# A change to a kernel

A Trainium2 kernel in Tile for eight cores. Each change is traced through the code before it is run; then its result is given, and at the end why.

## The inputs

From the reference program:

~~~python
D_MODEL = 1024
BATCH = 1
SEQ = 1024
DEPTH = 1
CHUNK = 64
EPS = 1e-6
RWKV_HEAD = 64
RWKV_HEADS = 8
RWKV_WIDTH = RWKV_HEADS * RWKV_HEAD
DECAY_LORA = 64
ICLR_LORA = 64
GATE_LORA = 128
GN_EPS = 64e-5
MLSTM_HEADS = 4
MLSTM_DK = 64
MLSTM_DV = 128
MLSTM_QK = MLSTM_HEADS * MLSTM_DK
MLSTM_WIDTH = MLSTM_HEADS * MLSTM_DV
CONV_WIDTH = 4
GATE_SOFTCAP = 15.0
MIX_WIDTH = RWKV_WIDTH + MLSTM_WIDTH
RWKV_COLS = 3 * RWKV_WIDTH + DECAY_LORA + ICLR_LORA + GATE_LORA
MLSTM_COLS = 2 * MLSTM_QK + 2 * MLSTM_WIDTH + 2 * MLSTM_HEADS
IN_COLS = RWKV_COLS + MLSTM_COLS
N_GROUPS = 4
EXPERTS_PER_GROUP = 8
N_EXPERTS = N_GROUPS * EXPERTS_PER_GROUP
TOP_K = 2
D_EXPERT = 256
kernel_name = 'hybrid_rwkv7_mlstm_hmoe_block'
~~~

The reference program's inputs, by name, type and shape, before any split over the cores:

~~~text
x: bfloat16 [1, 1024, 1024]
c: bfloat16 [1, 1024]
ada_w: bfloat16 [1, 1024, 6144]
ada_b: bfloat16 [1, 6144]
mix_norm_w: bfloat16 [1, 1024]
w_in: bfloat16 [1, 1024, 3336]
rwkv_mu: bfloat16 [1, 1792]
rwkv_w0: bfloat16 [1, 512]
rwkv_w_up: bfloat16 [1, 64, 512]
rwkv_a0: bfloat16 [1, 512]
rwkv_a_up: bfloat16 [1, 64, 512]
rwkv_g_up: bfloat16 [1, 128, 512]
rwkv_k_k: bfloat16 [1, 512]
rwkv_k_a: bfloat16 [1, 512]
rwkv_r_k: bfloat16 [1, 8, 64]
rwkv_gn_w: bfloat16 [1, 512]
rwkv_gn_b: bfloat16 [1, 512]
mlstm_conv_w: bfloat16 [1, 4, 512]
mlstm_conv_b: bfloat16 [1, 512]
mlstm_i_b: bfloat16 [1, 4]
mlstm_f_b: bfloat16 [1, 4]
mlstm_hn_w: bfloat16 [1, 512]
w_out: bfloat16 [1, 1024, 1024]
ffn_norm_w: bfloat16 [1, 1024]
moe_w_group: bfloat16 [1, 1024, 4]
moe_b_group: bfloat16 [1, 4]
moe_w_router: bfloat16 [1, 1024, 32]
moe_b_router: bfloat16 [1, 32]
moe_w_gate: bfloat16 [1, 32, 1024, 256]
moe_w_up: bfloat16 [1, 32, 1024, 256]
moe_w_down: bfloat16 [1, 32, 256, 1024]
final_norm_w: bfloat16 [1024]
~~~

## The kernel

This version passes the check below. Parts that the changes do not touch are left out, as marked.

~~~python
import concourse.bass as bass
from concourse import mybir
F32 = mybir.dt.float32
BF = mybir.dt.bfloat16
I32 = mybir.dt.uint32
FH = mybir.dt.float16
ALU = mybir.AluOpType
AF = mybir.ActivationFunctionType
AX = mybir.AxisListType
ALL = ("core_a", "core_b", "hbm")
GROUPS = [list(range(8))]
DECAY_C = 0.6065306597126334
# ... lines 13 to 39 left out
def kernel(tc, ins, outs):
# ... lines 41 to 44 left out
    V, A, G, T, SP = nc.vector, nc.scalar, nc.gpsimd, nc.tensor, nc.sync
# ... lines 46 to 49 left out
    with tc.sbuf_pool(name="const", bufs=1) as cp, tc.sbuf_pool(name="mid", bufs=1) as mp, \
            tc.psum_pool(name="ps", bufs=7) as pp, \
            tc.psum_pool(name="pf", bufs=1) as pfp, \
            tc.tile_pool(name="dram", bufs=1, space=bass.MemoryType.DRAM) as dp:
        def ps(dt=F32, n=512):
            return pp.tile([128, n], dt, name="psb", tag="psb")
        pfill = pfp.tile([128, 512], F32, name="pfill", tag="pfill")
        def fill(n):
            for _ in range(n):
                T.matmul(pfill[:], lhsT=onesb[:], rhs=rmask[:], start=True, stop=True)
# ... lines 60 to 69 left out
        A.activation(out=warm[:, 1:2], in_=warm[:, 0:1], func=AF.Tanh)
# ... lines 71 to 79 left out
        A.dma_start(out=xt[:], in_=ins["x"][0, bass.ds(pid * 128, 128), :])
        for i, n in enumerate(("mix_norm_w", "ffn_norm_w")):
            A.dma_start(out=prA[8 * i:8 + 8 * i, :], in_=rows(ins[n][0]))
        A.dma_start(out=prA[16:22, :], in_=rows(ins["ada_b"][0]))
# ... lines 84 to 93 left out
        for i, n in enumerate(("rwkv_w0", "rwkv_a0", "rwkv_k_k", "rwkv_k_a")):
            SP.dma_start(out=prow[3 + i:4 + i, 0:64], in_=ins[n][0].unsqueeze(0))
        SP.dma_start(out=prow[7:8, 0:64], in_=ins["rwkv_r_k"][0])
        for i, n in enumerate(("rwkv_gn_w", "rwkv_gn_b", "mlstm_hn_w")):
            SP.dma_start(out=prow[8 + i:9 + i, 0:64], in_=ins[n][0].unsqueeze(0))
# ... lines 99 to 104 left out
        SP.dma_start(out=ifb_b[:, 0:1], in_=ins["mlstm_i_b"][0, bass.ds(hid, 1)].unsqueeze(0).to_broadcast([8, 1]))
        SP.dma_start(out=ifb_b[:, 1:2], in_=ins["mlstm_f_b"][0, bass.ds(hid, 1)].unsqueeze(0).to_broadcast([8, 1]))
# ... lines 107 to 118 left out
        G.affine_select(out=ident[:], in_=ident[:], pattern=[[-1, 128]], compare_op=ALU.not_equal,
                        fill=1.0, base=0, channel_multiplier=1)
        identb = ct([128, 128], BF, "identb")
        V.tensor_copy(out=identb[:], in_=ident[:])
# ... lines 123 to 131 left out
        G.affine_select(out=mstr[:, 0, :], in_=bdo[:], pattern=[[1, 128]], compare_op=ALU.is_gt,
                        fill=0.0, base=0, channel_multiplier=-1)
        G.affine_select(out=mstr[:, 1, :], in_=bdo[:], pattern=[[1, 128]], compare_op=ALU.is_ge,
                        fill=0.0, base=0, channel_multiplier=-1)
# ... lines 136 to 138 left out
        V.tensor_copy(out=ident16[:], in_=ident[:])
# ... lines 140 to 142 left out
        for li, b in enumerate(levs):
# ... lines 144 to 146 left out
            G.affine_select(out=v[:, :, 1, :], in_=o[:, :, 1, :], pattern=[[-2 * b, n2], [0, b]],
                            compare_op=ALU.is_ge, fill=0.0, base=0, channel_multiplier=1)
            G.affine_select(out=v[:, :, 1, :], in_=v[:, :, 1, :], pattern=[[2 * b, n2], [0, b]],
                            compare_op=ALU.is_ge, fill=0.0, base=b - 1, channel_multiplier=-1)
        cneg = ct([128, 4, 128], BF, "cneg")
        G.memset(cneg[:], 0.0)
        G.affine_select(out=cneg[:], in_=cneg[:], pattern=[[0, 4], [1, 128]], compare_op=ALU.is_ge,
                        fill=-1e30, base=0, channel_multiplier=-1)
        selb = ct([72, 8, 128], BF, "selb")
        G.memset(selb[:], 0.0)
        for i in range(3):
            G.affine_select(out=selb[32 * i:32 * i + 8], in_=selb[32 * i:32 * i + 8], pattern=[[-1, 8], [0, 128]],
                            compare_op=ALU.not_equal, fill=1.0, base=0, channel_multiplier=1)
# ... lines 160 to 162 left out
        id64 = ct([128, 64], F32, "id64")
        for q in range(2):
            V.tensor_copy(out=id64[64 * q:64 * q + 64, :], in_=ident[64 * q:64 * q + 64, 64 * q:64 * q + 64])
# ... lines 166 to 168 left out
        G.affine_select(out=utri[:], in_=onesb[:], pattern=[[1, 128]], compare_op=ALU.is_gt, fill=0.0, base=0,
                        channel_multiplier=-1)
        iot = ct([128, 128], FH, "iot")
        G.iota(out=iot[:], pattern=[[1, 128]], base=0, channel_multiplier=0, allow_small_or_imprecise_dtypes=True)
        tid = ct([128, 8], F32, "tid")
        G.iota(out=tid[:], pattern=[[128, 8]], base=0, channel_multiplier=1, allow_small_or_imprecise_dtypes=True)
        spare = ct([128, 1], F32, "spare")
        G.iota(out=spare[:], pattern=[[0, 1]], base=1024, channel_multiplier=1, allow_small_or_imprecise_dtypes=True)
# ... lines 177 to 180 left out
        def rstd_of(src, tagp, n, eps, width, mp=None):
            junk = ct([128, 1024], F32, "sqj", mp)
            ss = ct([128, 1], F32, tagp + "ss")
            A.activation(out=junk[:, 0:width], in_=src, func=AF.Square, accum_out=ss[:])
# ... lines 185 to 188 left out
        def x_T(R):
            pt = pp.tile([128, 1024], BF, name="psb", tag="psb")
# ... lines 191 to 197 left out
            else:
                A.copy(out=dst, in_=pv)
        pA = pp.tile([128, 64], BF, name="psb", tag="psb")
        T.transpose(pA[:, 0:8], prC[:], identb[0:8, 0:8])
        cc = ct([128, 8], F32, "cc")
        V.tensor_copy(out=cc[:], in_=pA[:, 0:8])
        sg = ct([128, 8], F32, "sg")
        A.activation(out=sg[:], in_=cc[:], func=AF.Tanh, scale=0.5)
        sc = ct([128, 8], F32, "sc")
        V.tensor_scalar(out=sg[:], in0=sg[:], scalar1=0.5, scalar2=0.5, op0=ALU.mult, op1=ALU.add)
        V.tensor_mul(out=sc[:], in0=sg[:], in1=cc[:])
        def split3(dst, src, tagp):
            V.tensor_copy(out=dst[:, :, 0], in_=src)
            d1 = ct([128, 8], F32, tagp + "d1")
            V.tensor_tensor(out=d1[:], in0=src, in1=dst[:, :, 0], op=ALU.subtract)
            V.tensor_copy(out=dst[:, :, 1], in_=d1[:])
            V.tensor_tensor(out=dst[:, :, 2], in0=d1[:], in1=dst[:, :, 1], op=ALU.subtract)
# ... lines 215 to 218 left out
        pA = pp.tile([128, 64], BF, name="psb", tag="psb")
        T.transpose(pA[:, 0:22], prA[:], identb[0:22, 0:22])
        pcA = ct([128, 22], F32, "pcA")
        V.tensor_copy(out=pcA[:], in_=pA[:, 0:22])
# ... lines 223 to 231 left out
        v8 = lambda c0: wrows[:, c0:c0 + 512].rearrange("p (s f) -> p s f", s=8)
        wse = wsend[:].rearrange("p (h two) f -> p h two f", two=2)
        V.tensor_copy(out=wsend[:, :, 0:64], in_=v8(0))
        V.tensor_copy(out=wsend[:, :, 64:128], in_=v8(512))
        A.copy(out=wsend[:, :, 128:192], in_=v8(1024))
        A.copy(out=wsend[:, :, 192:256], in_=v8(RW + 1024))
        h4 = lambda c0, n: wrows[:, c0:c0 + 4 * n].rearrange("p (h f) -> p h f", h=4)
# ... lines 239 to 244 left out
        A.copy(out=wse[:, :, 0, 384:512], in_=vm4)
        V.tensor_copy(out=wse[:, :, 1, 384:448], in_=vm4[:, :, 64:128])
        modm = ct([128, 7], F32, "modm")
        V.tensor_reduce(out=modm[:, 0:6], in_=pmv.rearrange("p h i c -> p i h c"), axis=AX.XY, op=ALU.add)
        V.tensor_tensor(out=modm[:, 0:6], in0=modm[:, 0:6], in1=pcA[:, 16:22], op=ALU.add)
        V.tensor_copy(out=modm[:, 6:7], in_=r1[:])
        mod = ct([128, 8, 7], F32, "mod")
        exchange(tc, mod[:], modm[:], repeat="R p f -> S p R f")
        V.tensor_copy(out=wse[:, :, 1, 448:512], in_=vm4[:, :, 0:64])
        wrecv = ct([128, 8, 514], BF, "wrecv", ap_)
        exchange(tc, wrecv[:], wsend[:], stream="b", rearrange="R p S f -> S p R f")
# ... lines 256 to 260 left out
        SP.dma_start(out=brow[:, 0:4], in_=ins["moe_b_group"][0:1, :].to_broadcast([128, 4]))
        SP.dma_start(out=brow[:, 4:36], in_=ins["moe_b_router"][0:1, :].to_broadcast([128, 32]))
        fwb = ct([128, 1024], BF, "fwb")
        SP.dma_start(out=fwb[:], in_=ins["final_norm_w"][:].unsqueeze(0).to_broadcast([128, 1024]))
# ... lines 265 to 269 left out
        V.tensor_scalar(out=dg[:, 0, :], in0=ident[:], scalar1=r1[:], scalar2=None, op0=ALU.mult)
        pt = ps()
        T.matmul(pt[:, 0:128], lhsT=ones[:], rhs=dg[:, 0, :], start=True, stop=True)
        A.copy(out=rbo[:], in_=pt[:, 0:128])
# ... lines 274 to 276 left out
        V.tensor_copy(out=modt[:].rearrange("p (r f) -> p r f", r=8), in_=mod[:, :, 0:6])
        modf = modt[:]
        aT = ct([128, 2, 8], F32, "aT")
        for i, off in ((0, 8), (1, 32)):
            V.scalar_tensor_tensor(out=aT[:, i, :], in0=modf[:, off:off + 8], scalar=1.0, in1=pcA[:, 8 * i:8 + 8 * i],
                                   op0=ALU.add, op1=ALU.mult)
        sh3 = ct([128, 8, 3], BF, "sh3")
# ... lines 284 to 300 stand in the diff
            st, sp_ = j == 0, j == 7
            T.matmul(pbB[0:3, 256:512], lhsT=sh3[:, j, :], rhs=wl[:, j, :], start=st, stop=sp_)
        pbA = ps()
        for j in range(8):
            st, sp_ = j == 0, j == 7
            T.matmul(pbA[0:3, 0:384], lhsT=sh3[:, j, :], rhs=wrecv[:, j, 0:384], start=st, stop=sp_)
        pbC = ps()
        for j in range(8):
            st, sp_ = j == 0, j == 7
            T.matmul(pbC[0:3, 0:130], lhsT=sh3[:, j, :], rhs=wrecv[:, j, 384:514], start=st, stop=sp_)
        brl = ct([3, 256], F32, "brl", ae_)
        V.tensor_copy(out=brl[:], in_=pbB[0:3, 256:512])
# ... lines 313 to 316 left out
        A.copy(out=brw[:, 0:384], in_=pbA[0:3, 0:384])
        A.copy(out=brw[:, 384:514], in_=pbC[0:3, 0:130])
        lb = ct([128, 2], F32, "lb")
        V.tensor_copy(out=lb[:], in_=pbc[:, 0:2])
        lsend = ct([128, 2, 128], F32, "lsend", ae_)
        split_w(wrecv, 0, 0, 128)
        for i in range(2):
            p_ = ps()
            for j in range(8):
                for (w_, st, sp_) in ((whi, j == 0, False), (wlo, False, j == 7)):
# ... lines 327 to 344 left out
        def proj(c0, hh):
            p_ = ps()
            for j in range(8):
                for (w_, st, sp_) in ((whi, j == 0, False), (wlo, False, j == 7)):
                    T.matmul(p_[:], lhsT=w_[:, j, c0:c0 + 128], rhs=xT[:, j, 512 * hh:512 * hh + 512], start=st, stop=sp_)
# ... lines 350 to 364 left out
        def proj_qk():
# ... lines 366 to 370 left out
            V.tensor_copy(out=qraw[:, 0:3], in_=nfb[:, 4:5].to_broadcast([128, 3]))
        def proj_vm():
            for R in range(8):
                p_ = ps()
                for j in range(8):
                    for (w_, st, sp_) in ((whi, j == 0, False), (wlo, False, j == 7)):
# ... lines 377 to 380 left out
        def misc_a():
# ... lines 382 to 384 left out
            G.dma_start(out=part[:, :].rearrange("(r p) f -> p r f", p=128), in_=zb[:].unsqueeze(1).to_broadcast([128, 9, 1024]))
# ... lines 386 to 392 left out
        def misc_b():
            mrw = ct([128, 4, 8], F32, "mrw")
            V.tensor_copy(out=mrw[:, 0, :], in_=modf[:, 16:24])
            V.tensor_copy(out=mrw[:, 1, :], in_=aT[:, 1, :])
            V.tensor_copy(out=mrw[:, 2, :], in_=modf[:, 24:32])
            V.tensor_copy(out=mrw[:, 3, :], in_=modf[:, 40:48])
            pmr = ps()
            T.transpose(pmr[0:32, 0:128], mrw[:].rearrange("p a j -> p (a j)"), ident[:])
            mrt = ct([32, 128], F32, "mrt", mp)
            A.copy(out=mrt[:], in_=pmr[0:32, 0:128])
            mdr = dp.tile([4, 1024], F32, name="mdr")
            SP.dma_start(out=mdr[:, :].rearrange("a (j p) -> (a j) p", p=128), in_=mrt[:])
            return mrw, mdr
        def late_rows():
            gm = mp.tile([128, 2, 1024], F32, name="rowgm", tag="lrecv")
            shr = mp.tile([128, 1024], F32, name="rowsh", tag="oraw")
            gfr = mp.tile([128, 1024], F32, name="rowgf", tag="qraw")
            SP.dma_start(out=gm[:], in_=mdr[0:2, :].unsqueeze(0).to_broadcast([128, 2, 1024]))
            SP.dma_start(out=shr[:], in_=mdr[2:3, :].to_broadcast([128, 1024]))
            SP.dma_start(out=gfr[:], in_=mdr[3:4, :].to_broadcast([128, 1024]))
            return gm, shr, gfr
        def router_w():
# ... lines 415 to 417 left out
            G.tensor_tensor(out=wra[:], in0=wr32[:], in1=aT[:, 1, :].unsqueeze(2).to_broadcast([128, 8, 36]), op=ALU.mult)
            return wr32, wra
        def router_rows(wr32):
            pl = ps()
            for j in range(8):
                T.matmul(pl[:, 0:36], lhsT=mrw[:, 2, j:j + 1].to_broadcast([128, 128]), rhs=wr32[:, j, :],
# ... lines 424 to 426 left out
        mx = tc.sbuf_pool(name="mix", bufs=1, reuse_waits="tile")
# ... lines 428 to 430 left out
        SHARE = {"PTe": "at", "Pe": "bt", "Qe": "kt", "Qh": "bh", "P2": "kh", "Q2": "sq", "RHS": "lw", "SA": "lg", "DT32": "qsg", "UW": "shtmpf", "qtm": "shtmpf", "rkp": "sq", "PT": "sig", "WM": "cs",
                 "X": "csp", "D": "rn", "DT": "kkn", "AT16": "eGm", "yr": "eG", "kw": "kr", "yc0": "rr", "yc1": "km"}
# ... lines 433 to 435 left out
        S_ = {}
        def shift(t, i, name):
            o = xt_([128, 512], name)
            tm = pools[-1].tile([128, 512], F32, name="shtmp", tag="shtmp", bufs=2)
            A.activation(out=tm[:], in_=t[:, 1:513], func=AF.Identity, scale=om(i), bias=fb[:, i:i + 1])
            V.scalar_tensor_tensor(out=o[:], in0=t[:, 0:512], scalar=col(i), in1=tm[:], op0=ALU.mult, op1=ALU.add)
            return o
        def shift_full(src, i, name):
            o = xt_([128, 8, 128], name)
            tmp = xt_([128, 8, 128], "shtmpf")
            A.activation(out=tmp[:], in_=src, func=AF.Identity, scale=om(i))
            V.scalar_tensor_tensor(out=o[:, :, 1:128], in0=src[:, :, 0:127], scalar=col(i), in1=tmp[:, :, 1:128],
                                   op0=ALU.mult, op1=ALU.add)
            V.scalar_tensor_tensor(out=o[:, 1:8, 0], in0=src[:, 0:7, 127], scalar=col(i), in1=tmp[:, 1:8, 0],
# ... lines 450 to 454 left out
        idb = ident[:].unsqueeze(1).to_broadcast([128, 8, 128])
        id16b = ident16[:].unsqueeze(1).to_broadcast([128, 8, 128])
        def rw_prep():
# ... lines 458 to 468 left out
            kr = shift(pad["k"], 1, "kr")
            sq = xt_([128, 512], "sq")
            A.activation(out=sq[:], in_=kr[:], func=AF.Square, scale=k_k)
            sig = xt_([128, 512], "sig")
            A.activation(out=sig[:], in_=pw[:], func=AF.Tanh, bias=w0h, scale=0.5)
            V.tensor_scalar(out=sig[:], in0=sig[:], scalar1=0.5, scalar2=0.5, op0=ALU.mult, op1=ALU.add)
            at = xt_([128, 512], "at")
            A.activation(out=at[:], in_=pa[:], func=AF.Tanh, bias=a0h, scale=0.5)
            rr = shift(pad["r"], 0, "rr")
            yield
            pn = ps()
# ... lines 480 to 485 stand in the diff
            V.tensor_tensor(out=csp[:], in0=cs[:], in1=sig[:], op=ALU.subtract)
            km = xt_([128, 512], "km")
            V.tensor_scalar(out=km[:], in0=at[:], scalar1=kah, scalar2=kao[:], op0=ALU.mult, op1=ALU.add)
            V.tensor_mul(out=km[:], in0=km[:], in1=kr[:])
            rkp = xt_([128, 512], "rkp")
            V.scalar_tensor_tensor(out=rkp[:], in0=rr[:], scalar=r_k, in1=km[:], op0=ALU.mult, op1=ALU.mult)
            S_.update(locals())
            yield
            pb = ps()
            T.matmul(pb[:], lhsT=bdo[:], rhs=rkp[:], start=True, stop=True)
            yield
            vr = shift(pad["v"], 2, "vr")
            bon = xt_([128, 512], "bon")
            V.tensor_tensor(out=bon[:], in0=vr[:], in1=pb[:], op=ALU.mult)
# ... lines 500 to 509 stand in the diff
            A.activation(out=eGm[:], in_=cs[:], func=AF.Exp, scale=DECAY_C)
            A.activation(out=csp[:], in_=csp[:], func=AF.Exp, scale=-DECAY_C)
            eG = xt_([128, 512], "eG")
            A.activation(out=eG[:], in_=cs[:], func=AF.Exp, scale=-DECAY_C)
            KR = xt_([128, 4, 2, 128], "KR")
            bt = xt_([128, 512], "bt")
            V.scalar_tensor_tensor(out=bt[:], in0=at[:], scalar=1.0, in1=kkn[:], op0=ALU.add, op1=ALU.mult)
            V.scalar_tensor_tensor(out=bt[:], in0=bt[:], scalar=0.5, in1=eGm[:], op0=ALU.mult, op1=ALU.mult)
            V.tensor_tensor(out=KR[:, :, 0, :], in0=v4(kkn), in1=v4(csp), op=ALU.mult)
            V.tensor_tensor(out=KR[:, :, 1, :], in0=v4(rr), in1=v4(eG), op=ALU.mult)
            kt = xt_([128, 512], "kt")
            V.tensor_mul(out=kt[:], in0=km[:], in1=eGm[:])
            gC = c8(eG)[:, :, 63:64].to_broadcast([128, 8, 64])
# ... lines 523 to 525 left out
            G.tensor_tensor(out=c8(kh), in0=c8(kt), in1=gC, op=ALU.mult)
            S_.update(locals())
            yield
            eC = xt_([128, 8], "eC")
            for q in range(2):
                for hf in range(2):
                    V.tensor_copy(out=eC[64 * q:64 * q + 64, 4 * hf:4 * hf + 4], in_=c8(eG)[64 * hf:64 * hf + 64, q::2, 63])
            eCe = xt_([128, 8], "eCe")
# ... lines 534 to 543 stand in the diff
        def rw_main():
            KR, bt, kt, bh, kh, vr = (S_[n] for n in ("KR", "bt", "kt", "bh", "kh", "vr"))
            AT = xt_([128, 8, 2, 128], "AT")
            AK = xt_([128, 8, 2, 128], "AK")
            TM = xt_([128, 8, 4, 64], "TM")
            AT16 = xt_([128, 8, 128], "AT16", FH)
            for k in range(4):
                pr2, pt2 = [ps(), ps()], [ps(), ps()]
                HF = [slice(0, 64), slice(64, 128)]
                C_ = slice(128 * k, 128 * k + 128)
                for i, src in enumerate((bt, kt)):
                    for hf in range(2):
                        P_ = HF[hf]
                        T.matmul(pr2[hf][:, 256 * i:256 * i + 256], lhsT=src[P_, C_],
                                 rhs=KR[P_, k, :, :].rearrange("p a t -> p (a t)"), start=True, stop=True)
                for i in range(4):
                    for hf in range(2):
                        P_ = HF[hf]
                        srct = (KR[P_, k, 0, :], bh[P_, C_], kh[P_, C_], vr[P_, C_])[i]
                        T.transpose(pt2[hf][:, 64 * i:64 * i + 64], srct, ident[P_, P_])
                for hf in range(2):
                    b = 4 * hf + k
                    V.tensor_tensor(out=AT[:, b], in0=pr2[hf][:, 0:256].rearrange("p (a t) -> p a t", a=2), in1=mstr[:], op=ALU.mult)
# ... lines 567 to 574 stand in the diff
            X = xt_([128, 8, 128], "X", FH)
            DT32 = xt_([128, 8, 128], "DT32")
            lmb = lambda lv: ltm[:, lv, :].unsqueeze(1).to_broadcast([128, 8, 128])
            V.tensor_tensor(out=DT[:], in0=AT16[:], in1=lmb(0), op=ALU.mult)
            V.tensor_tensor(out=DT[:], in0=DT[:], in1=id16b, op=ALU.add)
            V.tensor_tensor(out=LT[:], in0=AT16[:], in1=lmb(1), op=ALU.mult)
            fl = lambda t, q: t[:, 4 * q:4 * q + 4].rearrange("p b t -> p (b t)")
            pd0 = pp.tile([128, 1024], FH, name="psb", tag="psb")
            for b in range(8):
                T.transpose(pd0[:, 128 * b:128 * b + 128], DT[:, b], ident16[:])
            A.copy(out=fl(D, 0), in_=pd0[:, 0:512])
            V.tensor_copy(out=fl(D, 1), in_=pd0[:, 512:1024])
            yield
            RHS = xt_([128, 8, 128], "RHS")
            p1 = ps()
            for lv in range(1, 6):
                b_ = levs[lv]
                half = lambda t, h: t.rearrange("p (k h b) -> p k h b", h=2, b=b_)[:, :, h, :]
# ... lines 593 to 599 stand in the diff
                for q in range(2):
                    bs = range(4 * q, 4 * q + 4)
                    px = ps()
                    for i, b in enumerate(bs):
                        T.matmul(px[:, 128 * i:128 * i + 128], lhsT=LT[:, b], rhs=D[:, b], start=True, stop=True)
                    A.copy(out=fl(X, q), in_=px[:])
                if lv < 5:
# ... lines 607 to 614 stand in the diff
                for q in range(2):
                    bs = range(4 * q, 4 * q + 4)
                    pd = ps()
                    pv = lambda c0: pd[:, c0:c0 + 256].rearrange("p (a k b) -> p a k b", a=4, b=b_)
                    if lv < 5:
                        for i, b in enumerate(bs):
                            T.matmul(pd[:, 64 * i:64 * i + 64], lhsT=DT[:, b], rhs=half(X[:, b], 0), start=True, stop=True)
                    for i, b in enumerate(bs):
                        T.matmul(pd[:, 256 + 64 * i:320 + 64 * i], lhsT=X[:, b], rhs=half(DT[:, b], 1), start=True, stop=True)
                    if lv < 5:
                        V.tensor_tensor(out=halfq(D, q, 0), in0=halfq(D, q, 0), in1=pv(0), op=ALU.add)
                    V.tensor_tensor(out=halfq(DT if lv < 5 else DT32, q, 1), in0=halfq(DT, q, 1), in1=pv(256), op=ALU.add)
                if lv < 5:
                    LT = LTn
# ... lines 629 to 631 left out
            UW = xt_([128, 8, 128], "UW")
            for q in range(2):
# ... lines 634 to 637 left out
                A.copy(out=fl(SA, q), in_=px[:])
            yield
            for q in range(2):
                bs = range(4 * q, 4 * q + 4)
                px = ps()
                for i, b in enumerate(bs):
                    T.matmul(px[:, 128 * i:128 * i + 128], lhsT=AT[:, b, 0, :], rhs=SA[:, b], start=True, stop=True)
                V.tensor_tensor(out=fl(RS, q), in0=fl(RHS, q), in1=px[:], op=ALU.subtract)
# ... lines 646 to 653 left out
            WM = xt_([128, 4, 128], "WM")
# ... lines 655 to 664 left out
            dE, dEe = S_["dE"], S_["dEe"]
# ... lines 666 to 676 left out
            V.tensor_tensor(out=Pe[O_], in0=dEe[O_], in1=b3(pe_)[O_], op=ALU.add)
            V.tensor_tensor(out=PT[O_], in0=dE[O_], in1=b3(po_)[O_], op=ALU.add)
            A.copy(out=Qe[O_], in_=b3(pq_)[O_])
            for q in range(2):
                h_, s_ = slice(64 * q, 64 * q + 64), slice(4 * q, 4 * q + 4)
                V.tensor_tensor(out=PTe[h_, s_], in0=dEe[h_, s_], in1=b3(pr_)[h_, s_], op=ALU.add)
            p3 = ps()
            for b in range(8):
                k = b % 4
                T.matmul(p3[hr(b), 128 * k:128 * k + 128], lhsT=UW[:, b, 64:128], rhs=AT[:, b, 1, :],
# ... lines 687 to 692 left out
            for q in range(2):
                h_, s_ = slice(64 * q, 64 * q + 64), slice(4 * q, 4 * q + 4)
                A.copy(out=P2[h_, s_], in_=b3(p2a)[h_, s_])
                V.tensor_copy(out=Q2[h_, s_], in_=b3(p2b)[h_, s_])
            A.copy(out=Qh[0:64, 0:4], in_=Qe[O_, 0:4])
            A.copy(out=Qh[64:128, 4:8], in_=Qe[O_, 4:8])
            S_.update(locals())
            yield
        def rw_chain():
            WM, P2, Q2, PTe, Qh, hr, AT, AK, UW, TM, KR, p3 = (S_[n] for n in ("WM", "P2", "Q2", "PTe", "Qh", "hr", "AT", "AK", "UW", "TM", "KR", "p3"))
# ... lines 703 to 707 left out
            S_.update(locals())
            for q in range(2):
                po = ps()
                h_ = hr(4 * q)
                for b in range(4 * q, 4 * q + 4):
# ... lines 713 to 720 left out
                    T.matmul(yo, lhsT=AT[:, b, 1, :], rhs=UW[:, b, 0:64], start=(b % 4 == 0), stop=False)
# ... lines 722 to 742 left out
        def rs_all():
            mv, msc = S_["mv"], S_["msc"]
# ... lines 745 to 754 left out
            S_["grs"] = t[:, 3, 0:8]
        def ml_prep():
            qk = xt_([128, 1024], "qk")
            A.activation(out=qk[:], in_=qraw[:, 3:1027], func=AF.Identity, scale=cvw[:, 3:4], bias=cvb[:, 1:2])
            qsg = xt_([128, 1024], "qsg")
            qtm = xt_([128, 1024], "qtm")
            for d in (1, 2, 3):
                tm = (qsg, qtm, qsg)[d - 1]
                A.activation(out=tm[:], in_=qraw[:, 3 - d:1027 - d], func=AF.Copy, scale=cvw[:, 3 - d:4 - d])
                G.tensor_tensor(out=qk[:], in0=qk[:], in1=tm[:], op=ALU.add)
                yield
            A.activation(out=qtm[:], in_=qk[:], func=AF.Tanh, scale=0.5)
            G.tensor_tensor(out=qtm[:], in0=qtm[:], in1=qk[:], op=ALU.mult)
            yield
            G.tensor_tensor(out=qk[:], in0=qtm[:], in1=qk[:], op=ALU.add)
            yield
            q8 = qk[0:64, :].rearrange("p (c t) -> p c t", t=128)
            kq = xt_([64, 8, 128], "kq")
            A.copy(out=kq[:].rearrange("p c t -> p (c t)"), in_=qk[64:128])
            S_["q8"], S_["kq"] = q8, kq
            yield
        def ml_gates():
# ... lines 777 to 780 left out
            for g_ in range(2):
                A.activation(out=gates[:, g_, :], in_=gp[0:8, 128 * g_:128 * g_ + 128], func=AF.Tanh,
                             scale=1.0 / 15.0, bias=ifb[:, g_:g_ + 1])
            V.memset(VG[:, :, 128:129], 1.0)
            lf = xt_([8, 128], "lf")
            A.activation(out=lf[:], in_=gates[:, 1, :], func=AF.Exp, scale=-15.0)
            S_["gates"], S_["lf"] = gates, lf
        def ml_osg():
            osg = S_["osg"] = xt_([128, 1024], "osg")
            A.activation(out=osg[64:128], in_=oraw[64:128, :], func=AF.Tanh, bias=fbh[64:128, :], scale=0.5)
            G.tensor_scalar(out=osg[64:128], in0=osg[64:128], scalar1=1.0, scalar2=None, op0=ALU.add)
        def ml_ln():
            lf = S_["lf"]
            A.activation(out=lf[:], in_=lf[:], func=AF.Ln, bias=1.0)
        def ml_gt():
            lg = shift_full(lrecv[:, :, 1, :], 12, "lg")
            lgf = S_["lgf"] = lg[:].rearrange("p r t -> p (r t)")
            A.activation(out=lgf, in_=lgf, func=AF.Tanh, scale=0.5)
            G.tensor_scalar(out=lgf, in0=lgf, scalar1=0.5, scalar2=0.5, op0=ALU.mult, op1=ALU.add)
            for _ in range(4):
                yield
            pgt = ps()
            for hf in range(2):
                T.matmul(pgt[64 * hf:64 * hf + 64, :], lhsT=gu[:], rhs=S_["lgf"][:, 512 * hf:512 * hf + 512], start=True, stop=True)
            gt = S_["gt"] = xt_([128, 512], "gt")
            A.copy(out=gt[:], in_=pgt[:])
            yield
        def ml_main():
            gates = S_["gates"]
            li = xt_([8, 128], "li")
            V.tensor_scalar(out=li[:], in0=gates[:, 0, :], scalar1=15.0, scalar2=None, op0=ALU.mult)
            lf = S_["lf"]
# ... lines 813 to 828 left out
            V.tensor_tensor(out=cwr[:], in0=cwr[:], in1=grow[:, 3, :], op=ALU.subtract)
# ... lines 830 to 843 left out
            V.scalar_tensor_tensor(out=gq[:, 0, :], in0=gb[:, 0, :], scalar=-LN32, in1=mrow[:], op0=ALU.add, op1=ALU.subtract)
            V.tensor_tensor(out=gq[:, 4, :], in0=li[:], in1=gb[:, 0, :], op=ALU.subtract)
            yield
            V.tensor_scalar(out=gq[:, 1, :], in0=gq[:, 4, :], scalar1=gb[:, 0, 127:128], scalar2=m0c[:, 1:2],
                            op0=ALU.add, op1=ALU.subtract)
            V.tensor_scalar(out=gq[:, 2, :], in0=mrow[:], scalar1=-1.0, scalar2=None, op0=ALU.mult)
            V.tensor_scalar(out=gq[:, 3, :], in0=gq[:, 0, :], scalar1=m0c[:, 0:1], scalar2=None, op0=ALU.add)
            yield
            g2 = xt_([8, 2, 128], "g2")
            V.tensor_copy(out=g2[:, 0, :], in_=gq[:, 0, :])
# ... lines 854 to 859 stand in the diff
            grx = xt_([72, 8, 128], "grx", BF)
            V.tensor_tensor(out=grx[:], in0=selb[:], in1=gp3[:, 0, :].unsqueeze(1).to_broadcast([72, 8, 128]), op=ALU.mult)
            pq = ps()
            for i in range(3):
                T.transpose(pq[:, 8 * i:8 * i + 8], gq[:, 1 + i, :], ident[0:8, 0:8])
            gT = xt_([128, 3, 8], "gT")
            A.activation(out=gT[:].rearrange("p a c -> p (a c)"), in_=pq[:, 0:24], func=AF.Exp)
# ... lines 867 to 875 left out
            q8, kq = S_["q8"], S_["kq"]
# ... lines 877 to 880 left out
            V.tensor_tensor(out=kw[:], in0=pk[:].rearrange("p (c k) -> p c k", k=64),
                            in1=gT[:, 0, :].unsqueeze(2).to_broadcast([128, 8, 64]), op=ALU.mult)
# ... lines 883 to 900 left out
            def outp(c):
# ... lines 902 to 904 left out
                A.copy(out=num[:, c, :], in_=p5[:, 0:129])
# ... lines 906 to 908 left out
            S_["num"], S_["msc"] = num, msc
# ... lines 910 to 925 left out
        def weave(*gens):
            gens = list(gens)
            while gens:
                for g in list(gens):
                    try:
                        next(g)
                    except StopIteration:
                        gens.remove(g)
        def chain(g1, g2, n):
            yield from g1
            for _ in range(n):
                yield next(g2, None)
        def run(g, n=100):
            for _ in range(n):
                next(g, None)
        rp, pvo, pvm, pqk, rp2 = rw_prep(), proj_vo(), proj_vm(), proj_qk(), rw_prep2()
# ... lines 942 to 949 left out
            for q in range(4):
                T.matmul(prb[hh][:, 128 * q:128 * q + 128], lhsT=ones[:], rhs=dg[:, 4 * hh + q, :], start=True, stop=True)
        for hh in range(2):
            A.copy(out=rb[:, 512 * hh:512 * hh + 512], in_=prb[hh][:])
        fb = ct([128, 5], F32, "fb")
        V.tensor_copy(out=fb[:], in_=pbf[:, 0:5])
        nfb = ct([128, 5], F32, "nfb")
# ... lines 957 to 963 stand in the diff
        T.transpose(pP[:, 0:18], prow[:], identb[0:18, 0:18])
        pcol = ct([128, 18], F32, "pcol")
        V.tensor_copy(out=pcol[:], in_=pP[:, 0:18])
        pom = ct([128, 18], F32, "pom")
        V.tensor_scalar(out=pom[:], in0=pcol[:], scalar1=-1.0, scalar2=1.0, op0=ALU.mult, op1=ALU.add)
        col = lambda i: pcol[:, i:i + 1]
        om = lambda i: pom[:, i:i + 1]
# ... lines 971 to 973 left out
        V.tensor_scalar(out=ph[:], in0=pcol[:], scalar1=0.5, scalar2=None, op0=ALU.mult)
        w0h, a0h, kah, hnh = (ph[:, i:i + 1] for i in (3, 4, 6, 10))
        kao = ct([128, 1], F32, "kao")
        V.tensor_scalar(out=kao[:], in0=kah, scalar1=-1.0, scalar2=1.0, op0=ALU.mult, op1=ALU.add)
        ifb = ct([8, 2], F32, "ifb")
        V.tensor_scalar(out=ifb[:], in0=ifb_b[:], scalar1=1.0 / 15.0, scalar2=None, op0=ALU.mult)
        wa = ct([128, 64], F32, "wa")
        V.tensor_copy(out=wa[:], in_=wa_b[:])
        gu = ct([128, 64], F32, "gu")
        V.tensor_copy(out=gu[:], in_=gu_b[:])
        cvb = ct([128, 2], F32, "cvb")
        V.tensor_reduce(out=cvb[:, 0:1], in_=cvw[:, 0:4], axis=AX.X, op=ALU.add)
        V.scalar_tensor_tensor(out=cvb[:, 1:2], in0=cvb[:, 0:1], scalar=fb[:, 4:5], in1=cvw[:, 4:5], op0=ALU.mult, op1=ALU.add)
        fbh = ct([128, 1], F32, "fbh")
        V.tensor_scalar(out=fbh[:], in0=fb[:, 3:4], scalar1=0.5, scalar2=None, op0=ALU.mult)
        prk.append(proj(0, 1))
        fold(prk[0], 0, pad["r"], 0)
        fold(prk[0], 64, pad["k"], 0)
        run(rp, 1)
        fold(prk[1], 0, pad["r"], 1)
# ... lines 994 to 1039 stand in the diff
        A.activation(out=warm[:, 1:2], in_=ones[0:1, 0:1], func=AF.Sqrt)
# ... lines 1041 to 1046 stand in the diff
            grs = S_["grs"]
            osv = osg[:].rearrange("p (b t) -> p b t", t=128)
            P_ = slice(64 * q, 64 * q + 64)
            p1 = ps()
            for k in range(4):
                b = 4 * q + k
                yn = pools[-1].tile([128, 128], F32, name="yn", tag="yn", bufs=6)
                V.tensor_scalar(out=yn[:, 0:64], in0=yb[q][:, 64 * k:64 * k + 64], scalar1=mv[:, b, 0:1], scalar2=grs[:, b:b + 1],
                                op0=ALU.subtract, op1=ALU.mult)
                A.activation(out=yn[:, 64:128], in_=num[:, b, 0:64], func=AF.Copy, scale=msc[:, 5, b:b + 1])
                T.transpose(p1[:, 128 * k:128 * k + 128], yn[:], ident[:])
            return p1
        def assemble2(q, p1):
            gt, bon, osg = (S_[n] for n in ("gt", "bon", "osg"))
# ... lines 1061 to 1064 left out
            A.activation(out=yc[:], in_=p1[0:64, :], func=AF.Identity, scale=gn_w[0:64, :], bias=gn_b[0:64, :])
# ... lines 1066 to 1070 left out
        for _ in range(8):
            next(rch, None)
            next(mlg, None)
        run(mlg)
        run(rch)
        rs_all()
        fill(6)
# ... lines 1078 to 1093 left out
        fill(6)
        for h in range(2):
            r_ = slice(4 * h, 4 * h + 4)
            A.copy(out=yhi[:, r_], in_=yrecv[:, r_])
            V.tensor_tensor(out=ylo[:, r_], in0=yrecv[:, r_], in1=yhi[:, r_], op=ALU.subtract)
        V.tensor_copy(out=wgu[0:1, 0:2, 0, 0:1], in_=yrecv[0:1, 0:2, 0:1])
        V.tensor_copy(out=wgu[0:1, 0:2, 0, 256:257], in_=yrecv[0:1, 0:2, 0:1])
        V.tensor_copy(out=wdn[0:1, 0:2, 0, 0:1], in_=yrecv[0:1, 0:2, 0:1])
# ... lines 1102 to 1118 left out
        for hh in range(2):
            sl = slice(512 * hh, 512 * hh + 512)
            V.tensor_tensor(out=xm[:, sl], in0=rowgm[:, 0, sl], in1=pws[hh][:], op=ALU.mult)
# ... lines 1122 to 1127 left out
            A.copy(out=xmT[:, 4 * hh + 2:4 * hh + 4].rearrange("p j t -> p (j t)"), in_=pt[:, 256:512])
        lrow = ct([128, 36], F32, "lrow")
        V.tensor_tensor(out=lrow[:], in0=plr[:, 0:36], in1=brow[:], op=ALU.add)
# ... lines 1131 to 1136 left out
        V.tensor_tensor(out=xa[:], in0=xm[:], in1=rowgm[:, 1, :], op=ALU.mult)
# ... lines 1138 to 1141 left out
        V.scalar_tensor_tensor(out=lgt[:], in0=pl[:, 0:36], scalar=r2, in1=lrow[:], op0=ALU.mult, op1=ALU.add)
        htok = ct([128, 1024], BF, "htok", lp_)
        V.scalar_tensor_tensor(out=htok[:], in0=xa[:], scalar=r2, in1=shr[:], op0=ALU.mult, op1=ALU.add)
# ... lines 1145 to 1147 left out
        V.tensor_reduce(out=gmx[:, 0:1], in_=lgt[:, 0:4], axis=AX.X, op=ALU.max)
        V.tensor_scalar(out=gmx[:, 1:2], in0=gmx[:, 0:1], scalar1=-1.0, scalar2=None, op0=ALU.mult)
        gex = ct([128, 4], F32, "gex")
        A.activation(out=gex[:], in_=lgt[:, 0:4], func=AF.Exp, bias=gmx[:, 1:2], accum_out=gmx[:, 2:3])
        V.reciprocal(out=gmx[:, 3:4], in_=gmx[:, 2:3])
        goh = ct([128, 4], F32, "goh")
        V.tensor_scalar(out=goh[:], in0=lgt[:, 0:4], scalar1=gmx[:, 0:1], scalar2=None, op0=ALU.is_equal)
        gcum = ct([128, 4], F32, "gcum")
        V.tensor_tensor_scan(out=gcum[:], data0=ones[:, 0:4], data1=goh[:], initial=0.0, op0=ALU.mult, op1=ALU.add)
        V.tensor_scalar(out=gcum[:], in0=gcum[:], scalar1=1.0, scalar2=None, op0=ALU.is_equal)
        V.tensor_mul(out=goh[:], in0=goh[:], in1=gcum[:])
        el = ct([128, 4, 8], F32, "el")
        V.tensor_tensor(out=el[:], in0=lgt[:, 4:36].rearrange("p (g e) -> p g e", g=4),
                        in1=goh[:].unsqueeze(2).to_broadcast([128, 4, 8]), op=ALU.mult)
        selt = ct([128, 8], F32, "selt")
        V.tensor_reduce(out=selt[:], in_=el[:].rearrange("p g e -> p e g"), axis=AX.X, op=ALU.add)
        top = ct([128, 8], F32, "top")
        V.max(out=top[:], in_=selt[:])
# ... lines 1166 to 1168 left out
        V.tensor_scalar(out=oh[:, 0, :], in0=selt[:], scalar1=top[:, 0:1], scalar2=None, op0=ALU.is_equal)
        V.tensor_tensor_scan(out=cum[:], data0=ones[:, 0:8], data1=oh[:, 0, :], initial=0.0, op0=ALU.mult, op1=ALU.add)
        V.scalar_tensor_tensor(out=oh[:, 0, :], in0=cum[:], scalar=1.0, in1=oh[:, 0, :], op0=ALU.is_equal, op1=ALU.mult)
        V.tensor_scalar(out=rest[:], in0=oh[:, 0, :], scalar1=-1.0, scalar2=1.0, op0=ALU.mult, op1=ALU.add)
        V.scalar_tensor_tensor(out=oh[:, 1, :], in0=selt[:], scalar=top[:, 1:2], in1=rest[:], op0=ALU.is_equal, op1=ALU.mult)
        V.tensor_tensor_scan(out=cum[:], data0=ones[:, 0:8], data1=oh[:, 1, :], initial=0.0, op0=ALU.mult, op1=ALU.add)
        V.scalar_tensor_tensor(out=oh[:, 1, :], in0=cum[:], scalar=1.0, in1=oh[:, 1, :], op0=ALU.is_equal, op1=ALU.mult)
        tw = ct([128, 4], F32, "tw")
        V.tensor_tensor(out=tw[:, 0:1], in0=top[:, 1:2], in1=top[:, 0:1], op=ALU.subtract)
        A.activation(out=tw[:, 1:2], in_=tw[:, 0:1], func=AF.Exp)
        V.tensor_scalar(out=tw[:, 2:3], in0=tw[:, 1:2], scalar1=1.0, scalar2=None, op0=ALU.add)
        V.reciprocal(out=tw[:, 2:3], in_=tw[:, 2:3])
        V.scalar_tensor_tensor(out=tw[:, 2:3], in0=tw[:, 2:3], scalar=0.5, in1=gmx[:, 3:4], op0=ALU.mult, op1=ALU.mult)
# ... lines 1182 to 1186 left out
        V.tensor_tensor(out=comb[:], in0=goh[:].unsqueeze(2).to_broadcast([128, 4, 8]),
                        in1=wi[:].unsqueeze(1).to_broadcast([128, 4, 8]), op=ALU.mult)
# ... lines 1189 to 1197 left out
        V.tensor_tensor(out=exb[:], in0=inc[:], in1=m32[:], op=ALU.subtract)
# ... lines 1199 to 1203 left out
        V.tensor_copy(out=tk[:, :, :, 0], in_=tid[:].unsqueeze(2).to_broadcast([128, 8, 4]))
        V.tensor_copy(out=tk[:, :, :, 1], in_=call[:])
        V.tensor_tensor(out=tk[:, :, :, 2], in0=call[:], in1=tk[:, :, :, 1], op=ALU.subtract)
# ... lines 1207 to 1223 left out
        def chunk(ep, hook=None):
            et = lambda shape, dt, n, e: ep.tile(shape, dt, name=n, tag="%s%d" % (n, e))
            xgs, cwts, igs, sls = [], [], [], []
            for e in range(4):
                oh_ = ep.tile([128, 8, 128], BF, name="oh_", tag="oh_", bufs=3)
                V.tensor_tensor(out=oh_[:], in0=iot[:].unsqueeze(1).to_broadcast([128, 8, 128]),
                                in1=pos16[:, e, :].unsqueeze(2).to_broadcast([128, 8, 128]), op=ALU.is_equal)
# ... lines 1231 to 1242 left out
            for e in range(4):
                sl, cwt, ig = sls[e], cwts[e], igs[e]
                V.tensor_tensor(out=cwt[:], in0=sl[:, 1:2], in1=sl[:, 2:3], op=ALU.add)
                V.scalar_tensor_tensor(out=sl[:, 3:4], in0=sl[:, 3:4], scalar=spare[:], in1=spare[:],
                                       op0=ALU.mult, op1=ALU.subtract)
                V.tensor_tensor(out=ig[:, 1:2], in0=sl[:, 0:1], in1=sl[:, 3:4], op=ALU.subtract)
            if hook:
                hook()
            def front(e):
# ... lines 1252 to 1256 left out
                A.copy(out=xgT[:, 512:1024], in_=px[:, 512:1024])
                return xgT
            def gateup(e, xgT):
# ... lines 1260 to 1265 left out
                A.activation(out=sg_[:], in_=ph[:, 0:256], func=AF.Tanh, scale=0.5)
# ... lines 1267 to 1270 left out
            def down(e, ac):
                ye = ep.tile([128, 1024], BF, name="ye", tag="xg%d" % e)
                for hh in range(2):
# ... lines 1274 to 1279 left out
                    else:
                        A.activation(out=ye[:, 512:1024], in_=po[:], func=AF.Copy, scale=cwts[e][:])
# ... lines 1282 to 1304 left out
        for hh in range(2):
# ... lines 1306 to 1309 left out
            V.tensor_tensor(out=x2[:, sl], in0=gfr[:, sl], in1=pt[:], op=ALU.mult)
# ... lines 1311 to 1324 left out
~~~

## The check

Each version is built for the chip and then run in the instruction-level simulator with its race detector on. The run must end, and the outputs must be finite and agree with the reference within bounds. A version can fail by a data race, a semaphore race, a deadlock, NaN or inf, wrong values, a read of memory that it has not written, or a refusal by the build. The simulator fills memory that was never written with NaN and refuses most reads of bytes that still belong to an earlier tile. Tile gives a tile its slot at its first write; tiles of one tag take their slots in the order in which the code first writes them, while other ready work may be reordered; a deadlock over slots is found when the kernel is built.

## Change 1, to the kernel above

~~~diff
--- before.py
+++ after.py
@@ -284,17 +284,17 @@
         split3(sh3, modf[:, 0:8], "sh")
         whi = ct([128, 8, 770], BF, "whi", ap_)
         wlo = ct([128, 8, 770], FH, "wlo", ap_)
+        def split_w(src, s0, c0, n, js=range(8)):
+            for j in js:
+                A.activation(out=whi[:, j, c0:c0 + n], in_=src[:, j, s0:s0 + n], func=AF.Copy, scale=aT[:, 0, j:j + 1])
+                V.scalar_tensor_tensor(out=wlo[:, j, c0:c0 + n], in0=src[:, j, s0:s0 + n], scalar=aT[:, 0, j:j + 1],
+                                       in1=whi[:, j, c0:c0 + n], op0=ALU.mult, op1=ALU.subtract)
         def split_pool(src, s0, c0, n):
             tmp = mp.tile([128, 8, n], F32, name="spt", tag="ysend")
             for j in range(8):
                 A.activation(out=whi[:, j, c0:c0 + n], in_=src[:, j, s0:s0 + n], func=AF.Copy, scale=aT[:, 0, j:j + 1])
             G.tensor_tensor(out=tmp[:], in0=src[:, :, s0:s0 + n], in1=aT[:, 0, :].unsqueeze(2).to_broadcast([128, 8, n]), op=ALU.mult)
             G.tensor_tensor(out=wlo[:, :, c0:c0 + n], in0=tmp[:], in1=whi[:, :, c0:c0 + n], op=ALU.subtract)
-        def split_w(src, s0, c0, n, js=range(8)):
-            for j in js:
-                A.activation(out=whi[:, j, c0:c0 + n], in_=src[:, j, s0:s0 + n], func=AF.Copy, scale=aT[:, 0, j:j + 1])
-                V.scalar_tensor_tensor(out=wlo[:, j, c0:c0 + n], in0=src[:, j, s0:s0 + n], scalar=aT[:, 0, j:j + 1],
-                                       in1=whi[:, j, c0:c0 + n], op0=ALU.mult, op1=ALU.subtract)
         split_w(wl, 0, 514, 256)
         pbB = ps()
         for j in range(8):
@@ -480,6 +480,8 @@
             T.matmul(pn[:], lhsT=bdo[:], rhs=sq[:], start=True, stop=True)
             rn = xt_([128, 512], "rn")
             V.tensor_scalar(out=rn[:], in0=pn[:], scalar1=1e-24, scalar2=None, op0=ALU.max)
+            S_.update(locals())
+            yield
             cs = xt_([128, 512], "cs")
             V.tensor_tensor_scan(out=cs[:], data0=rmask[:], data1=sig[:], initial=0.0, op0=ALU.mult, op1=ALU.add)
             csp = xt_([128, 512], "csp")
@@ -500,10 +502,11 @@
             S_.update(locals())
             yield
         def rw_prep2():
-            kr, rr, at, cs, csp, km, rn = (S_[n] for n in ("kr", "rr", "at", "cs", "csp", "km", "rn"))
+            rn = S_["rn"]
             A.activation(out=rn[:], in_=rn[:], func=AF.Ln)
             A.activation(out=rn[:], in_=rn[:], func=AF.Exp, scale=-0.5)
             yield
+            kr, rr, at, cs, csp, km = (S_[n] for n in ("kr", "rr", "at", "cs", "csp", "km"))
             kkn = xt_([128, 512], "kkn")
             V.scalar_tensor_tensor(out=kkn[:], in0=kr[:], scalar=k_k, in1=rn[:], op0=ALU.mult, op1=ALU.mult)
             eGm = xt_([128, 512], "eGm")
@@ -534,10 +537,10 @@
             V.tensor_copy(out=eCe[0:64, :], in_=eC[0:64, :])
             V.tensor_copy(out=eCe[64:128, :], in_=eC[0:64, :])
             dEe = xt_([128, 8, 64], "dEe")
-            G.tensor_tensor(out=dEe[:], in0=id64[:].unsqueeze(1).to_broadcast([128, 8, 64]),
+            V.tensor_tensor(out=dEe[:], in0=id64[:].unsqueeze(1).to_broadcast([128, 8, 64]),
                             in1=eCe[:].unsqueeze(2).to_broadcast([128, 8, 64]), op=ALU.mult)
             dE = xt_([128, 8, 64], "dE")
-            G.tensor_tensor(out=dE[:], in0=id64[:].unsqueeze(1).to_broadcast([128, 8, 64]),
+            V.tensor_tensor(out=dE[:], in0=id64[:].unsqueeze(1).to_broadcast([128, 8, 64]),
                             in1=eC[:].unsqueeze(2).to_broadcast([128, 8, 64]), op=ALU.mult)
             S_.update(locals())
             yield
@@ -567,8 +570,8 @@
                     V.tensor_tensor(out=AK[:, b], in0=pr2[hf][:, 256:512].rearrange("p (a t) -> p a t", a=2), in1=mstr[:], op=ALU.mult)
                     A.copy(out=TM[:, b].rearrange("p i c -> p (i c)"), in_=pt2[hf][:, 0:256])
                 yield
-            for q in range(2):
-                V.tensor_copy(out=AT16[:, 4 * q:4 * q + 4], in_=AT[:, 4 * q:4 * q + 4, 0, :])
+            V.tensor_copy(out=AT16[:, 0:4], in_=AT[:, 0:4, 0, :])
+            A.copy(out=AT16[:, 4:8], in_=AT[:, 4:8, 0, :])
             D = xt_([128, 8, 128], "D", FH)
             DT = xt_([128, 8, 128], "DT", FH)
             LT = pools[-1].tile([128, 8, 128], FH, name="LT", tag="LT", bufs=2)
@@ -593,7 +596,7 @@
                 halfq = lambda t, q, h: t[:, 4 * q:4 * q + 4].rearrange("p a (k h b) -> p a k h b", h=2, b=b_)[:, :, :, h, :]
                 if lv < 5:
                     LTn = pools[-1].tile([128, 8, 128], FH, name="LT", tag="LT", bufs=2)
-                    (V if lv == 1 else G).tensor_tensor(out=LTn[:], in0=AT16[:], in1=lmb(lv + 1), op=ALU.mult)
+                    V.tensor_tensor(out=LTn[:], in0=AT16[:], in1=lmb(lv + 1), op=ALU.mult)
                 else:
                     G.tensor_copy(out=DT32[:].rearrange("p a (k h b) -> p (a k) h b", h=2, b=b_)[:, :, 0, :],
                                   in_=DT[:].rearrange("p a (k h b) -> p (a k) h b", h=2, b=b_)[:, :, 0, :])
@@ -607,8 +610,8 @@
                     for b in (2 * lv - 2, 2 * lv - 1):
                         T.matmul(p1[:, 64 * b:64 * b + 64], lhsT=AK[:, b, 0, :], rhs=TM[:, b, 3, :], start=True, stop=True)
                 yield
-                if lv == 3:
-                    G.tensor_tensor(out=AT[:, :, 0, :], in0=AT[:, :, 0, :], in1=idb, op=ALU.add)
+                if lv == 5:
+                    V.tensor_tensor(out=AT[:, :, 0, :], in0=AT[:, :, 0, :], in1=idb, op=ALU.add)
                 if lv == 5:
                     A.mul(out=RHS[:, :, 0:64], in_=p1[:].rearrange("p (b c) -> p b c", c=64), mul=-1.0)
                     A.mul(out=RHS[:, :, 64:128], in_=TM[:, :, 0, :], mul=-1.0)
@@ -854,6 +857,8 @@
             V.tensor_copy(out=g2[:, 1, :], in_=gq[:, 4, :])
             for i in range(3):
                 V.tensor_copy(out=gp3[32 * i:32 * i + 8], in_=g2[:])
+                if i == 1:
+                    yield
                 if i < 2:
                     V.tensor_tensor(out=g2[:], in0=g2[:], in1=gp3[32 * i:32 * i + 8], op=ALU.subtract)
             yield
@@ -957,7 +962,7 @@
         V.tensor_scalar(out=nfb[:], in0=fb[:], scalar1=-1.0, scalar2=None, op0=ALU.mult)
         vmb = ct([128, 130], F32, "vmb")
         V.tensor_copy(out=vmb[:], in_=pbv[:, 0:130])
-        split_w(wrecv, 128, 128, 128)
+        split_w(wrecv, 256, 256, 128)
         prk = [proj(0, 0)]
         V.tensor_copy(out=prow[0:11, 64:128], in_=prow[0:11, 0:64])
         pP = pp.tile([128, 64], BF, name="psb", tag="psb")
@@ -994,46 +999,49 @@
         fold(prk[1], 64, pad["k"], 1)
         run(rp, 1)
         split_w(wrecv, 384, 384, 130)
+        split_pool(wrecv, 128, 128, 128)
         edge(pad["r"], 0)
         edge(pad["k"], 1)
         run(rp, 1)
-        split_pool(wrecv, 256, 256, 128)
-        run(pvo, 1)
+        mlp, mlg, mgt = ml_prep(), ml_main(), ml_gt()
+        run(pqk, 1)
+        run(rp, 1)
+        run(pqk)
+        run(rp2, 1)
+        run(rp, 1)
+        run(mlp, 2)
+        run(pvm, 4)
         wout = misc_a()
-        run(rp, 1)
         run(rp2, 1)
         run(pvm)
-        run(rp2, 1)
-        run(pvo)
         ml_gates()
         ml_ln()
         A.activation(out=warm[:, 1:2], in_=warm[:, 0:1], func=AF.Exp)
+        run(mlp, 1)
+        run(pvo, 1)
+        run(mlg, 1)
+        run(rp, 1)
+        run(pvo)
         run(rp)
+        run(mlg, 1)
         ml_osg()
-        mlp, mlg, mgt = ml_prep(), ml_main(), ml_gt()
         run(mgt, 1)
-        run(pqk, 1)
-        run(mlg, 1)
-        run(pqk)
-        run(mlg, 1)
-        run(mlp, 1)
         sA.__exit__(None, None, None)
         mx2 = tc.sbuf_pool(name="mix2", bufs=1, reuse_waits="tile", side="right")
         pools.append(mx2.__enter__())
         rwm = rw_main()
         ysend = ct([128, 8, 128], F32, "ysend", mp)
-        for _ in range(4):
-            next(rwm, None)
-            next(mlp, None)
-        fill(12)
+        run(rwm, 4)
+        fill(10)
         run(rwm, 1)
-        run(rp2)
-        mrw, mdr = misc_b()
-        rowgm, shr, gfr = late_rows()
         for i in range(10):
             next(rwm, None)
-            next(mlg, None)
-            fill(1)
+            if i == 1:
+                run(rp2)
+                mrw, mdr = misc_b()
+                rowgm, shr, gfr = late_rows()
+            else:
+                next(mlg, None)
             if i % 2 == 0:
                 next(mlp, None)
                 next(mgt, None)
@@ -1041,6 +1049,7 @@
         wr32, wra = router_w()
         for _ in range(5):
             next(rwm, None)
+            next(mlg, None)
             next(mlg, None)
         def assemble1(q):
             gt, bon, osg, yb, mv, num, msc = (S_[n] for n in ("gt", "bon", "osg", "yb", "mv", "num", "msc"))
~~~

### Trace

1. The diff, in order.
 - `split_w` is defined before `split_pool`; both bodies are unchanged (`whi`, `wlo`, tag "ysend").
 - `rw_prep` gains `S_.update(locals())` and a `yield` after `rn`.
 - `rw_prep2` fetches only `rn` first, and the other six names after its first yield.
 - `dEe` and `dE` move from G to V.
 - The second half of `AT16` moves to A. Every `LTn` is now on V.
 - The identity add into `AT[:, :, 0, :]` moves from `lv == 3` on G to `lv == 5` on V.
 - The `gp3` loop gains a yield at `i == 1`.
 - `split_w` now handles columns 256:384, and `split_pool` handles 128:256.
 - The driver runs qk, then vm, then vo. `mlp` starts before `mgt`, the tail of `rp2` moves to `i == 1`, and fill counts change.

2. Column splits. Does a projection read `whi`/`wlo` before they are written? `wsend` places v at 128:192, o at 192:256, the gathered q/k columns at 256:384, and the vm columns from 384. `split_w(wrecv, 256, 256, 128)` precedes `run(pqk, 1)`. `split_w(wrecv, 384, 384, 130)` precedes `run(pvm, 4)`. `split_pool(wrecv, 128, 128, 128)` precedes `run(pvo, 1)`. Together with 0:128 and 514:770 the 770 columns are all written once. The column arguments inside `proj_qk`, `proj_vm` and `proj_vo` are left out; the layout and the old driver's order agree with this. `split_pool` reads SBUF only on G, so no PSUM access appears there. Its "ysend" temporary ends its use before `ysend` is written.

3. Stages of `rw_prep`. The third `run(rp, 1)` follows both edges and ends at the yield after `rr`. Stage 4 is now `pn`, `rn`, update, yield. Stage 5 is `cs`, `csp`, `km`, `rkp`, update, yield. Stage 6 is `pb`; stage 7 is `vr` and `bon`. The driver runs stage 4, finishes `pqk`, then runs `rp2` stage 1, which needs only `S_["rn"]`. Stage 5 follows, and the second `run(rp2, 1)` fetches `kr, rr, at, cs, csp, km`, all local by then. `rn` is changed in place by Ln and Exp and read by `kkn` through tile dependencies. No name is missing.

4. `vr` and `rw_main`. Stage 6 runs before `run(pvo)`, but only multiplies `bdo` by `rkp`. `run(rp)` comes after `run(pvo)`, so `pad["v"]` is projected before `shift(pad["v"], 2, "vr")`. `pb` holds one of seven psb slots across `run(pvo)`, leaving six for projections. `rw_main` fetches `KR, bt, kt, bh, kh, vr`: the first five from the update after `kh`, the last from the final update of `rw_prep`. All precede `run(rwm, 4)`.

5. Late tail of `rp2`. At `i == 1`, `run(rp2)` builds `eC`, `eCe`, `dEe`, `dE`. It reads `eG`, whose tag no later tile reuses. By then `AT16`, `D`, `DT` and `X` have taken the slots of `eGm`, `rn`, `kkn` and `csp`; does the tail read any of those? The printed tail reads `eG` and `id64` only. `rw_main` takes `S_["dE"]` after the level loop, which is after `i == 1`. V reading two broadcast SBUF inputs at partition 0 is a legal operand pair, and both inputs start in the same quadrant, which the Trainium skill's VectorE page asks for.

6. `AT16` and `AT`. `AT16[:, 0:4]` comes from V and 4:8 from A, two disjoint halves covering all eight blocks; `DT` and `LT` read them under tile tracking. The add of `idb` at `lv == 5` changes only `AT[:, :, 0, :]`. The levels use `AT16`, `AK` and `TM`, not `AT`. The product `lhsT=AT[:, b, 0, :]`, `rhs=SA` comes after the loop, so the identity is included exactly once. `LT` keeps two buffers: level 1's new tile coexists with the current one, and level 2's waits for level 1's last matmul.

7. Tag "shtmpf". `qtm` and the temporary in `shift_full` share it. Formerly `run(mgt, 1)` came before the first step of `mlp`; now `qtm` is first written at `d == 2`, and `run(mgt, 1)` writes the temporary afterwards, while `qtm` is still used at `i == 0` (Tanh, multiply) and `i == 2` (the add into `qk`). Is this a slot cycle? The temporary waits for that last add. The Tanh, multiply and add need only `qk` and `qtm`; they take no new slot and read neither `lg` nor the temporary. That work is ready and may be scheduled ahead of the blocked activation. `lg`, and the `gm` load into the "lrecv" slot, are delayed behind it, but nothing in steps 4 and 5 of `mlp` waits for either. `kq` is a separate tile. The wait graph has no loop. The slot count of `xt_` is left out; one slot is the worst case and still resolves.

8. Other shared slots. `qsg` is last used at `d == 3`, the third `mlp` step, before `DT32` at level 5. `gfr` takes "qraw" after all three taps and the `d = 0` read; `shr` takes "oraw" after `ml_osg`. `SA` takes "lg" after the level loop; `pgt` reads `lg` at `i == 6`, and even if a matching write of `SA` came earlier in code, `pgt` depends on neither `SA` nor `UW`. `rkp` takes "sq" after the `pn` matmul.

9. `ml_main` against `kq`. `mlp` does three steps early, then steps at `i = 0, 2, 4`, so `S_["kq"]` is set at the end of `i == 4`. `mlg` makes steps 1 and 2 early, step 3 at `i == 0`, none at `i == 1`, steps 4, 5, 6 at `i = 2, 3, 4`, and step 7 at `i == 5`. The line `q8, kq = S_["q8"], S_["kq"]` must therefore lie in step 7 or later. Four yields are printed before it, counting the new one, putting it at step 5 at least. Lines 813 to 828, 830 to 843 and 867 to 875 are left out, so the remaining yields cannot be counted. The printed lines show no failure here, only an unproved margin of two yields.

10. The new `gp3` yield. At `i == 1` the copy to partitions 32:40 is done, then control leaves, then the subtraction forms the third term in `g2`. `g2` and `gp3` belong to this generator alone, so the values are unchanged. `ml_gates` follows `run(pvm)`, `ml_ln` follows it, and `run(mlg, 1)` follows both, so `gates` and `lf` exist.

11. Remaining driver. `ml_osg` follows `run(pvo)`. All projections end before `sA.__exit__`, and the same generators still cross the opening of `mx2` at the same stages. `misc_b` defines `mdr` before `late_rows` and `mrw` before any use of it in `router_rows`. Fewer `fill` calls touch only `pfill`. The extra `mlg` steps and the final `run(mlg)` complete `num` and `msc` before `rs_all`.

12. Weighing. No fault follows from the printed lines. The riskiest new access is the `shift_full` temporary queued behind a live `qtm`; it closes because `G.tensor_tensor(out=qk[:], in0=qtm[:], in1=qk[:], op=ALU.add)` depends on nothing that the temporary blocks. The residual doubt is the hidden yield count before `kq` is fetched, then scheduling over that slot. The forecast is a pass.

Verdict before the run: it passes the check (chance of passing: 76 in 100).

### Result

The version deadlocked.

~~~text
concourse.bass_interp.DeadlockException: Deadlock detected!
Tile shtmpf_1075 (needed by I-1076, InstActivation from kernel.py::446) is waiting for a slot of tag 'shtmpf' (without tag= or offset=, a tile's tag is its name) of pool 'mix' (bufs=1); all of that tag's slots are held by qtm_816.
Tile psb_1116 (needed by I-1122, InstMatmult from kernel.py::566) is waiting for a slot of tag 'psb' (without tag= or offset=, a tile's tag is its name) of pool 'ps' (bufs=7); all of that tag's slots are held by psb_1091, psb_1092, psb_1093, psb_1094, psb_1113, psb_1114, psb_1115.
If the tiles on a line above must be live at the same time, raise bufs= for their tag or give some of them another tag.
Core 0, ins I-1077, InstTensorScalarPtr from kernel.py::447 deadlocked waiting for instruction I-1076, InstActivation from kernel.py::446 to complete in instruction I-1077
Core 0, ins I-1078, InstTensorScalarPtr from kernel.py::449 deadlocked waiting for instruction I-1076, InstActivation from kernel.py::446 to complete in instruction I-1078
Core 0, ins I-1078, InstTensorScalarPtr from kernel.py::449 deadlocked waiting for instruction I-1077, InstTensorScalarPtr from kernel.py::447 to start in instruction I-1078
Core 0, ins I-1079, InstTensorCopy from kernel.py::451 deadlocked waiting for instruction I-1076, InstActivation from kernel.py::446 to complete in instruction I-1079
Core 0, ins I-1079, InstTensorCopy from kernel.py::451 deadlocked waiting for instruction I-1078, InstTensorScalarPtr from kernel.py::449 to start in instruction I-1079
Core 0, ins I-1080, InstActivation from kernel.py::801 deadlocked waiting for instruction I-1078, InstTensorScalarPtr from kernel.py::449 to complete in instruction I-1080
Core 0, ins I-1080, InstActivation from kernel.py::801 deadlocked waiting for instruction I-1077, InstTensorScalarPtr from kernel.py::447 to complete in instruction I-1080
[cut]
~~~

## Trying a fix

Step 7 of the trace found this place: `shtmpf_1075`, for I-1076 in `shift_full`, waits on `qtm_816` (bufs=1). It counted on qtm's later Tanh, multiply and add overtaking. Instead `psb_1116`, the fourth psb tile of `k = 1`, finds all seven slots held; the message is cut, so the queues stalling behind I-1076 and I-1077 is likely. Those three uses must precede `run(mgt, 1)`.

~~~diff
--- before.py
+++ after.py
@@ -1018,5 +1018,5 @@
         ml_ln()
         A.activation(out=warm[:, 1:2], in_=warm[:, 0:1], func=AF.Exp)
-        run(mlp, 1)
+        run(mlp, 3)
         run(pvo, 1)
         run(mlg, 1)
~~~

`run(mlp, 2)` and `run(mlp, 3)` make five steps, so the Tanh, the multiply and the last add reading `qtm` are traced before `shift_full` writes its temporary; that slot wait then points only backwards. Steps 4 and 5 create no tile, and `kq` moves from `i == 4` to `i == 0`, ahead of its reader. Other steps keep their order. The risk left is a second stall over the psb slots, `pb` being held across `run(pvo)`, or a fault in left-out lines. Chance of passing: 77 in 100.

The patched version passed the check.

The pass confirms that the `shtmpf` slot wait was the fault and that no second one was hidden; it was not run on a chip. It does not prove the stall guessed as "likely". "Those three uses must precede `run(mgt, 1)`" is too strong: `run(mgt, 1)` before `qtm`'s first write would also order the pair. The patch cures the fault, but gives up the interleaving of `mlp`'s steps 4 and 5 with `rw_main`.

## Why change 1 failed

The deciding rule comes from the check's slot rule and the message: with one slot, the first write of the next tile waits for every use of the previous one, later-coded uses included. Permission to reorder other ready work does not help where `manual_schedule` fixes an engine's order, as it does here for the Scalar engine: later uses on that engine stay behind the blocked write.

Before the change, `run(mgt, 1)` stood ahead of every `mlp` step, so `shift_full`'s temporary was written and read in code before `qtm` was first written.

On a chip. The build stops while the instructions are being ordered, so no program exists and nothing reaches a chip.

The trace in hindsight. Step 7 found the exact pair, then closed it with "That work is ready and may be scheduled ahead of the blocked activation." and "The wait graph has no loop." It checked data inputs and new slots, but not the order of work on the engine. The result shows that the release never came. The printed code showed the danger: `A.activation(out=qtm[:], in_=qk[:], func=AF.Tanh, scale=0.5)` shares the Scalar engine with the temporary's first write and stands later in code.

Step 7 also took the harm to be limited to `lg` and the `gm` load. It did not ask what happens to the psb slots if the `TM` copies, on the Scalar engine too, and the Vector products into `AT` and `AK` stall behind the temporary and its readers. Step 12 called this the riskiest new access and still repeated the closure. Step 8 used the same argument for `SA` and `pgt`: that `pgt` depends on neither `SA` nor `UW` would not place its read of `lg` ahead of a write of `SA` that came earlier in code.

Step 11 was also wrong that the generators cross the opening of `mx2` at the same stages: `mlp` had made one step there before, three after the change, and five in the patched version. Step 9's doubt about `kq` was not the fault; the patched version leaves the `mlg` steps unchanged and sets `kq` at `i == 0`.

To carry over. When a driver reorders generators whose tiles share a one-slot tag, check that every use of the earlier tile stands in code before the later tile's first write. Where `tc.manual_schedule` makes an engine issue its instructions in the order written, count a release as unproved if it needs later-coded work on the engine of that blocked write.
